# Pooled and convolved token mixing, routed top-two experts, layer norms

A Trainium2 kernel in raw Bass, and a series of changes to it. Each change is traced through the code, then its result is given.

The kernel projects 576 tokens, mixes them through pooling and convolution branches, projects back with a residual and a layer norm, and routes each token to two of 32 experts in four groups. Expert tiles of 64 slots run through a ring of three weight slots in `blocks`: the sync engine loads `w1`, `w3` and `w2`, the tensor engine gathers rows with one-hot matmuls and runs the expert, and the scalar and vector engines copy its results out of PSUM. GpSimd adds each tile's rows into `sums_dram` by indirect DMA, and further tiles run for experts that overflow. A last layer norm reads the sums back into `total`, writes `normed` and stores the rows. Every engine has its own instruction stream, and counting semaphores order all of them, including successive instructions on one engine.

## The inputs

The reference program's inputs, by name, type and shape:

~~~text
x_prompt: float32 [1, 512, 1024]
x_sample: float32 [8, 8, 1024]
state_pool: float32 [8, 15, 512]
state_conv: float32 [8, 2, 512]
w_in: float32 [1024, 2048]
w_pool_map: float32 [4, 128, 128]
pool_scale: float32 [512]
conv_w: float32 [3, 512]
w_out: float32 [1024, 1024]
ln1_g: float32 [1024]
ln1_b: float32 [1024]
w_group: float32 [1024, 4]
b_group: float32 [4]
w_expert: float32 [1024, 32]
b_expert: float32 [32]
w1: float32 [32, 1024, 512]
w3: float32 [32, 1024, 512]
w2: float32 [32, 512, 1024]
ln2_g: float32 [1024]
ln2_b: float32 [1024]
~~~

## The kernel

This version passes the check below. Parts that the changes do not touch are left out, as marked.

~~~python
from contextlib import ExitStack
import concourse.bass as bass
from concourse import mybir
F32 = mybir.dt.float32
BF16 = mybir.dt.bfloat16
I32 = mybir.dt.int32
ALU = mybir.AluOpType
ACT = mybir.ActivationFunctionType
AX = mybir.AxisListType
P = 128
D = 1024
KD = D // P
SEQ = 512
NB, NS = 8, 8
T = SEQ + NB * NS
HALF = T // 2
NT = 5
ROWS = [P, P, P, P, NB * NS]
DP = 512
NG = DP // P
HIST, CHIST = 15, 2
PV = HIST + SEQ
VEXT = PV + NB * (HIST + NS)
PU = CHIST + SEQ
UEXT = PU + NB * (CHIST + NS)
VTAIL = HIST * (1 + NB)
UTAIL = CHIST * (1 + NB)
EG, EPG = 4, 8
E = EG * EPG
NR = EG + E
F = 512
KF = F // P
SLOTS = 64
XTILES = (2 * T) // SLOTS
TILES = E + XTILES
NQ = (T - 1) // SLOTS
ALPHA = 2.0 ** 0.25
EPS = 1e-5
RING = 3
BLK = KD * F
FH = F // 2
DH = D // 2
KH = KD // 2
BH, BY, BX, BXT, BHT = range(5)
def build(nc, x_prompt, x_sample, state_pool, state_conv, w_in, w_pool_map, pool_scale, conv_w, w_out,
          ln1_g, ln1_b, w_group, b_group, w_expert, b_expert, w1, w3, w2, ln2_g, ln2_b,
          y_prompt, y_sample, pool_prompt, conv_prompt, pool_sample, conv_sample):
    ctx = ExitStack()
    with ctx:
        def sb(name, shape, dt=F32):
            return ctx.enter_context(nc.sbuf_tensor(name, shape, dt))
        def sem(name):
            return ctx.enter_context(nc.semaphore(name))
        sums_dram = nc.dram_tensor("expert_sums", (T + SLOTS, D), F32).ap()
        x_tok = sb("x_tok", [P, NT, D])
        blocks = sb("blocks", [P, 9, BLK])
        io = sb("io", [P, 6, D])
        equal = sb("equal", [P, 2 * NT, SLOTS])
        w_router = sb("w_router", [P, KD, NR])
        b_router = sb("b_router", [P, NR])
        ln1 = sb("ln1", [P, 2, D])
        ident = sb("ident", [P, P])
        before = sb("before", [P, P], BF16)
        ones = sb("ones", [P, P], BF16)
        iota = sb("iota", [P, SLOTS])
        rev = sb("rev", [P, EPG])
        edges = sb("edges", [P, NQ])
        tokval = sb("tokval", [P, NT])
        pad_row = sb("pad_row", [P, 1])
        chan = sb("chan", [P, NG, 4])
        w_map = sb("w_map", [P, NG, P])
        logits = sb("logits", [P, NT, NR])
        stats = sb("stats", [P, 2, 6])
        mv = sb("mv", [P, 2])
        rstd = sb("rstd", [P, NT, 2])
        std = sb("std", [P, 1])
        eps = sb("eps", [P, 2])
        gates = sb("gates", [P, NT, 2])
        rel = sb("rel", [P, 2 * NT])
        slot_row = sb("slot_row", [P, TILES], I32)
        slot_gate = sb("slot_gate", [P, TILES])
        scatter_idx = sb("scatter_idx", [P, 1], I32)
        extra = sb("extra", [1, XTILES + 1], I32)
        w1_slot = [blocks[:, b, :].rearrange("p (k f) -> p k f", k=KD) for b in (0, 3, 7)]
        w3_slot = [blocks[:, b, :].rearrange("p (k f) -> p k f", k=KD) for b in (1, 4, 8)]
        w2_slot = [blocks[:, b, :].rearrange("p (k d) -> p k d", k=KF) for b in (2, 5, 6)]
        w13_slot = [blocks[:, b:b + 2, :].rearrange("p m (k f) -> p m k f", k=KD) for b in (0, 3, 7)]
        ye = [io[:, u, :] for u in range(RING)]
        win_a = blocks[:, 7, :].rearrange("p (k c) -> p k c", k=KD)
        win_b = blocks[:, 8, :].rearrange("p (k c) -> p k c", k=KD)
# ... lines 91 to 119 left out
        def router_memory():
            areas = [[3 * D, 2 * NG * T], [2 * NG * T + D, 6 * D]]
            def take(*shape):
                n = 1
                for s in shape:
                    n *= s
                a = next(a for a in areas if a[0] + n <= a[1])
                a[0] += n
                v = io_flat[:, a[0] - n:a[0]]
                names = ["a", "b", "c", "d"][:len(shape)]
                if len(shape) > 1:
                    v = v.rearrange(f"p ({' '.join(names)}) -> p {' '.join(names)}",
                                    **dict(zip(names[1:], shape[1:])))
                return v
# ... lines 134 to 148 left out
        pos, quot, base, expert, tile_no, col = [take(NT * 2) for _ in range(6)]
        hot_col = io_flat[:, 0:640].rearrange("p (a c) -> p a c", a=10)
        hot_tile = io_flat[:, 640:640 + 10 * TILES].rearrange("p (a c) -> p a c", a=10)
        slot_val = io_flat[:, 1140:1140 + 20 * TILES].rearrange("p (a b c) -> p a b c", a=10, b=2)
        over = io_flat[:, 2140:2140 + XTILES * E].rearrange("p (a e) -> p a e", a=XTILES)
        over_n = take(XTILES)
        head = blocks[:, 0:3, :].rearrange("p a b -> p (a b)")
        total = head[:, 0:NT * D].rearrange("p (j d) -> p j d", j=NT)
        normed = head[:, NT * D:NT * 2 * D].rearrange("p (j d) -> p j d", j=NT)
        ln2 = head[:, NT * 2 * D:NT * 2 * D + 2 * D].rearrange("p (a d) -> p a d", a=2)
        ps = ctx.enter_context(nc.psum_tensor("ps", [P, 8, 512], F32))
        x_loaded = [sem(f"x_loaded{j}") for j in range(NT)]
        value_loaded = [sem(f"value_loaded{c}") for c in range(NG)]
        win_loaded = [sem(f"win_loaded{c}") for c in range(1, 4)]
        wout_loaded = [sem(f"wout_loaded{h}") for h in range(2)]
        rows_loaded = sem("rows_loaded")
        router_loaded = sem("router_loaded")
        ln1_loaded = sem("ln1_loaded")
# ... lines 167 to 169 left out
        x_turned = sem("x_turned")
        xT_act, xT_dve = sem("xT_act"), sem("xT_dve")
        rows_turned = sem("rows_turned")
        rows_kept = sem("rows_kept")
# ... lines 174 to 190 left out
        table_done, table_ready = sem("table_done"), sem("table_ready")
        extra_ready = sem("extra_ready")
        w1_loaded = [sem(f"w1_loaded{u}") for u in range(RING)]
        w3_loaded = [sem(f"w3_loaded{u}") for u in range(RING)]
        w2_loaded = [sem(f"w2_loaded{u}") for u in range(RING)]
        matched, rel_moved = sem("matched"), sem("rel_moved")
        hot_ready = sem("hot_ready")
        fetched, xe_kept = sem("fetched"), sem("xe_kept")
        xe_turned, xeT_ready = sem("xe_turned"), sem("xeT_ready")
        h_done, silu_ready, h_ready = sem("h_done"), sem("silu_ready"), sem("h_ready")
        h_turned, hT_ready = sem("h_turned"), sem("hT_ready")
        y_done, ylo_kept, yhi_kept = sem("y_done"), sem("ylo_kept"), sem("yhi_kept")
        index_ready, issued = sem("index_ready"), sem("issued")
        scattered = sem("scattered")
        ln2_loaded = sem("ln2_loaded")
        total_loaded = [sem(f"total_loaded{j}") for j in range(NT)]
        bias_ready, centred = sem("bias_ready"), sem("centred")
        gained = sem("gained")
        dve_out, pool_out = sem("dve_out"), sem("pool_out")
        out_stored = sem("out_stored")
        step = sem("step")
        block = ctx.enter_context(nc.Block())
        def wait(eng, semaphore, value):
            if not (isinstance(value, int) and value == 0):
                eng.wait_ge(semaphore, value)
        turn_banks = [4, 5, 0, 1, 2, 3, 4, 5, 2, 3]
        def token_rows(tensor_prompt, tensor_sample, j):
            if j < NT - 1:
                return tensor_prompt[0, j * P:(j + 1) * P, :]
            return tensor_sample.rearrange("b s d -> (b s) d")
        @block.sync
        def _(sp):
            win = w_in.rearrange("(p k) c -> p k c", k=KD)
            wout = w_out.rearrange("(j p) d -> p j d", p=P)
            def load_x(j):
                sp.dma_start(x_tok[0:ROWS[j], j, :], token_rows(x_prompt, x_sample, j)).then_inc(x_loaded[j], 16)
            def load_values(c):
                sp.dma_start(win_a[:, :, c * P:(c + 1) * P], win[:, :, c * P:(c + 1) * P]).then_inc(value_loaded[c], 16)
# ... lines 229 to 233 left out
            for c in range(1, NG):
                load_values(c)
            sp.dma_start(pool_rows[0:NB * HIST, :], state_pool.rearrange("b h c -> (b h) c")).then_inc(rows_loaded, 16)
            sp.dma_start(conv_rows[0:NB * CHIST, :], state_conv.rearrange("b h c -> (b h) c")).then_inc(rows_loaded, 16)
            sp.dma_start(chan_rows[0:3, :], conv_w).then_inc(rows_loaded, 16)
            sp.dma_start(chan_rows[3:4, :], pool_scale.rearrange("(a c) -> a c", a=1)).then_inc(rows_loaded, 16)
            sp.dma_start(w_map[:, :, :], w_pool_map.rearrange("g c e -> c g e")).then_inc(rows_loaded, 16)
            sp.dma_start(win_b, win[:, :, 2 * DP:3 * DP]).then_inc(win_loaded[0], 16)
            sp.dma_start(w_router[:, :, 0:EG], w_group.rearrange("(p k) c -> p k c", k=KD)).then_inc(router_loaded, 16)
            sp.dma_start(w_router[:, :, EG:NR], w_expert.rearrange("(p k) c -> p k c", k=KD)).then_inc(router_loaded, 16)
            sp.dma_start(b_router[:, 0:EG], b_group.partition_broadcast(P)).then_inc(router_loaded, 16)
            sp.dma_start(b_router[:, EG:NR], b_expert.partition_broadcast(P)).then_inc(router_loaded, 16)
            sp.wait_ge(rows_kept, 2)
            sp.dma_start(ln1[:, 0, :], ln1_g.partition_broadcast(P)).then_inc(ln1_loaded, 16)
            sp.dma_start(ln1[:, 1, :], ln1_b.partition_broadcast(P)).then_inc(ln1_loaded, 16)
            def load_w1(u, e):
                load_in(w1_slot[u], w1, e, w1_loaded[u])
            def load_w3(u, e):
                load_in(w3_slot[u], w3, e, w3_loaded[u])
            def load_in(slot, w, e, loaded):
                src = w[e] if isinstance(e, int) else w[bass.DynSlice(e, 1)].rearrange("e d f -> (e d) f")
                sp.dma_start(slot.rearrange("p (g c) f -> p g c f", g=2),
                             src.rearrange("(g p c) f -> p g c f", g=2, c=KH)).then_inc(loaded, 16)
            def load_w2(u, e):
                sp.dma_start(w2_slot[u], expert_w2(e)).then_inc(w2_loaded[u], 16)
            def expert_w2(e):
                src = w2[e] if isinstance(e, int) else w2[bass.DynSlice(e, 1)].rearrange("e f d -> (e f) d")
                return src.rearrange("(k p) d -> p k d", p=P)
# ... lines 262 to 265 left out
            sp.dma_start(win_a, win[:, :, 3 * DP:4 * DP]).then_inc(win_loaded[1], 16)
            load_w1(1, 1)
            load_w3(1, 1)
            sp.wait_ge(in_done, 8)
            sp.dma_start(win_b, win[:, :, DP:2 * DP]).then_inc(win_loaded[2], 16)
# ... lines 271 to 276 left out
            sp.wait_ge(tail_stored, 64)
            load_w2(1, 1)
            load_w2(2, 2)
            sp.wait_ge(out_done, 2 * NT - 1)
            load_w1(2, 2)
            load_w3(2, 2)
            def load_tile(u, seq, e):
                sp.wait_ge(h_done, seq - 2)
                load_w1(u, e)
                load_w3(u, e)
                sp.wait_ge(y_done, seq - 2)
                load_w2(u, e)
            with sp.Fori(1, E // RING) as n:
                for u in range(RING):
                    load_tile(u, n * RING + u, n * RING + u)
            for e in range(E // RING * RING, E):
                load_tile(e % RING, e, e)
            sp.wait_ge(extra_ready, 1)
            n_extra = sp.value_load(extra[0:1, XTILES:XTILES + 1], min_val=0, max_val=XTILES)
            with sp.If(n_extra > 0):
                sp.wait_ge(y_done, E - 2)
                e = sp.value_load(extra[0:1, 0:1], min_val=0, max_val=E - 1)
                load_w1(2, e)
                load_w3(2, e)
                load_w2(2, e)
            with sp.If(n_extra > 1):
                with sp.Fori(1, n_extra) as v:
                    sp.wait_ge(y_done, v + E)
                    e = sp.value_load(extra[0:1, bass.DynSlice(v, 1)], min_val=0, max_val=E - 1)
                    load_w1(2, e)
                    load_w3(2, e)
                    load_w2(2, e)
            sp.wait_ge(y_done, E - 1)
            sp.dma_start(ln2[:, 0, :], ln2_g.partition_broadcast(P)).then_inc(ln2_loaded, 16)
            sp.dma_start(ln2[:, 1, :], ln2_b.partition_broadcast(P)).then_inc(ln2_loaded, 16)
            sp.wait_ge(scattered, n_extra * 16 + 16 * E)
            for j in range(NT):
                r = ROWS[j]
                sp.dma_start(total[0:r, j], sums_dram[j * P:j * P + r]).then_inc(total_loaded[j], 16)
            for j in range(NT):
                if j % 2:
                    sp.wait_ge(pool_out, j // 2 + 1)
                else:
                    sp.wait_ge(dve_out, j // 2 + 1)
                sp.dma_start(token_rows(y_prompt, y_sample, j), normed[0:ROWS[j], j, :]).then_inc(out_stored, 16)
            sp.wait_ge(out_stored, 16 * NT)
        @block.tensor
        def _(pe):
            x_view = x_tok[:, :, :].rearrange("p j (q k) -> p j k q", k=KD)
            pe.wait_ge(consts_made, 1)
            def turn_x(j):
                r = ROWS[j]
                pe.wait_ge(x_loaded[j], 16)
                for h in range(2):
                    if j >= 3:
                        pe.wait_ge(xT_dve if h else xT_act, (1, 3)[j - 3])
                    b = turn_banks[(2 * j + h) ]
                    for i in range(4):
                        mm = pe.transpose(ps[:, b, i * r:(i + 1) * r], x_view[0:r, j, 4 * h + i, :], ident[0:r, 0:r])
                    mm.then_inc(x_turned, 1)
            for j in range(3):
                turn_x(j)
            def turn_rows():
                pe.wait_ge(rows_loaded, 80)
                for g in range(NG):
                    mm = pe.transpose(ps[:, 6, g * 120:(g + 1) * 120], pool_rows[0:120, g * P:(g + 1) * P],
                                      ident[0:120, 0:120])
                mm.then_inc(rows_turned, 1)
                for g in range(NG):
                    pe.transpose(ps[:, 7, g * 4:(g + 1) * 4], chan_rows[0:4, g * P:(g + 1) * P], ident[0:4, 0:4])
                    mm = pe.transpose(ps[:, 7, 16 + g * 16:32 + g * 16], conv_rows[0:16, g * P:(g + 1) * P],
                                      ident[0:16, 0:16])
                mm.then_inc(rows_turned, 1)
            def project(c):
                part, g = c // NG, c % NG
                if part == 0:
                    pe.wait_ge(value_loaded[g], 16)
                elif g == 0:
                    pe.wait_ge(win_loaded[part - 1], 16)
                if c in (2, 3) or 4 <= c < 10:
                    pe.wait_ge(in_act, c - 1)
                elif c >= 10:
                    pe.wait_ge(in_dve, c - 9)
                w = (win_a, win_b)[part % 2]
                for h in range(2):
                    if c == 0 and h:
                        turn_x(3)
                        turn_x(4)
                    if c == 0:
                        pe.wait_ge(xT_act, (3, NT)[h])
                        pe.wait_ge(xT_dve, (3, NT)[h])
                    for k in range(KD):
                        mm = pe.matmul(ps[:, 2 * (c % 2) + h, 0:HALF], w[:, k, g * P:(g + 1) * P],
                                       xT[:, k, h * HALF:(h + 1) * HALF], start=(k == 0), stop=(k == KD - 1))
                mm.then_inc(in_done, 1)
            def pool_map(g):
                pe.wait_ge(pooled_ready, g + 1)
                if g:
                    pe.wait_ge(map_kept, g)
                else:
                    pe.wait_ge(rows_kept, 2)
                for h in range(2):
                    mm = pe.matmul(ps[:, 6 + h, 0:HALF], w_map[:, g, :], pooled[:, h * HALF:(h + 1) * HALF],
                                   start=True, stop=True)
                mm.then_inc(map_done, 1)
            def turn_tail(tail, n):
                for g in range(NG):
                    pe.transpose(ps[0:n, 4, g * P:(g + 1) * P], tail[:, g, 0:n], ident[:, :])
                    mm = pe.transpose(ps[0:NB * n, 5, g * P:(g + 1) * P], tail[:, g, n:n + NB * n], ident[:, :])
                mm.then_inc(tail_turned, 1)
# ... lines 387 to 406 left out
            def out_project(h, j):
                o = h * (NT - 1) + j
                r = ROWS[j]
                if o >= 4:
                    pe.wait_ge(out_kept, o - 3)
                w = (win_a, win_b)[h]
                for k in range(KD):
                    mm = pe.matmul(ps[0:r, o % 4, :], mixT[:, k, j * P:j * P + r], w[:, k, :],
                                   start=(k == 0), stop=(k == KD - 1))
                mm.then_inc(out_done, 1)
            def out_project_samples():
                j, o = NT - 1, 2 * (NT - 1)
                pe.wait_ge(out_kept, o - 3)
                for k in range(KD):
                    for h in range(2):
                        mm = pe.matmul(ps[64 * h:64 * h + 64, o % 4, :], mixT[:, k, SEQ:T], (win_a, win_b)[h][:, k, :],
                                       start=(k == 0), stop=(k == KD - 1))
                mm.then_inc(out_done, 1)
# ... lines 425 to 437 left out
            def route(j):
                r = ROWS[j]
                pe.wait_ge(x1T_act, j + 1)
                pe.wait_ge(x1T_dve, j + 1)
                if j >= 2:
                    pe.wait_ge(logits_kept, j - 1)
                for k in range(KD):
                    mm = pe.matmul(ps[0:r, 6 + j % 2, 0:NR], x1T[:, k, 0:r], w_router[:, k, :],
                                   start=(k == 0), stop=(k == KD - 1))
                mm.then_inc(logits_done, 1)
# ... lines 448 to 474 left out
            def fetch(seq, i):
                pe.wait_ge(hot_ready, seq + 1)
                for j in range(NT):
                    for g in range(2):
                        mm = pe.matmul(ps[64 * g:64 * g + 64, BX, :], hot[i][:, j, :], x_tok[:, j, g * DH:(g + 1) * DH],
                                       start=(j == 0), stop=(j == NT - 1))
                mm.then_inc(fetched, 1)
            def turn_tile(seq):
                pe.wait_ge(xe_kept, seq + 1)
                v = xe.rearrange("p (q c) -> p c q", c=KH)
                for c in range(KH):
                    mm = pe.transpose(ps[:, BXT, c * P:(c + 1) * P], v[:, c, :], ident[:, :])
                mm.then_inc(xe_turned, 1)
            def hidden(u, n, seq):
                pe.wait_ge(w1_loaded[u], n * 16 + 16)
                pe.wait_ge(w3_loaded[u], n * 16 + 16)
                pe.wait_ge(xeT_ready, seq + 1)
                for k in range(KD):
                    x = xeT[:, k % KH, k // KH * SLOTS:(k // KH + 1) * SLOTS]
                    for g in range(2):
                        mm = pe.matmul(ps[64 * g:64 * g + 64, BH, :].rearrange("p (m f) -> p m f", m=2), x,
                                       w13_slot[u][:, :, k, g * FH:(g + 1) * FH], start=(k == 0), stop=(k == KD - 1))
                mm.then_inc(h_done, 1)
            def turn_hidden(seq):
                pe.wait_ge(h_ready, seq + 1)
                for c in range(2):
                    mm = pe.transpose(ps[:, BHT, c * P:(c + 1) * P], h_rows[:, c * P:(c + 1) * P], ident[:, :])
                mm.then_inc(h_turned, 1)
            def down(u, n, seq):
                pe.wait_ge(w2_loaded[u], n * 16 + 16)
                wait(pe, ylo_kept, seq)
                wait(pe, yhi_kept, seq)
                pe.wait_ge(hT_ready, seq + 1)
                for k in range(KF):
# ... lines 509 to 512 left out
            def tile(u, n, seq, following):
                hidden(u, n, seq)
                if following is not None:
                    fetch(seq + 1, following)
                turn_hidden(seq)
                if following is not None:
                    turn_tile(seq + 1)
                down(u, n, seq)
            def token_table():
                pe.wait_ge(table_rhs_ready, 1)
                for g in range(2):
                    for a in range(2 * NT):
                        mm = pe.matmul(ps[64 * g:64 * g + 64, 7, 0:2 * TILES], hot_col[:, a, :],
                                       slot_val[:, a, :, :].rearrange("p b c -> p (b c)"), start=(a == 0),
                                       stop=(a == 2 * NT - 1))
                mm.then_inc(table_done, 1)
# ... lines 529 to 538 left out
            with pe.Fori(1, E // RING) as n:
                for u in range(RING):
                    tile(u, n, n * RING + u, (u + 1) % RING)
            tile(0, E // RING, E - 2, 1)
            tile(1, E // RING, E - 1, None)
            pe.wait_ge(extra_ready, 1)
            n_extra = pe.value_load(extra[0:1, XTILES:XTILES + 1], min_val=0, max_val=XTILES)
            with pe.If(n_extra > 0):
                with pe.Fori(0, n_extra) as v:
                    fetch(v + E, 2)
                    turn_tile(v + E)
                    tile(2, v + E // RING, v + E, None)
        @block.scalar
        def _(act):
            def copy(out, in_, **kw):
                return nc.scalar.activation(out, in_, ACT.Copy, **kw)
            for j in range(NT):
                r = ROWS[j]
                act.wait_ge(x_turned, 2 * j + 1)
                copy(xT[:, 0:4, j * P:j * P + r],
                     ps[:, turn_banks[(2 * j) ], 0:4 * r].rearrange("p (k t) -> p k t", k=4)).then_inc(xT_act, 1)
            def keep_values(g):
                act.wait_ge(in_done, g + 1)
                if g >= 2:
                    act.wait_ge(pooled_ready, g - 1)
                    act.wait_ge(vtail_kept, g - 1)
                b = 2 * (g % 2)
                v = vext[g % 2]
                copy(v[:, HIST:HIST + HALF], ps[:, b, 0:HALF])
                copy(v[:, HIST + HALF:PV], ps[:, b + 1, 0:SEQ - HALF])
                copy(v[:, PV:VEXT].rearrange("p (b t) -> p b t", b=NB)[:, :, HIST:],
                     ps[:, b + 1, SEQ - HALF:HALF].rearrange("p (b t) -> p b t", b=NB)).then_inc(in_act, 1)
            def keep_map(g):
                act.wait_ge(map_done, g + 1)
                nc.scalar.activation(mixT[:, g, 0:HALF], ps[:, 6, 0:HALF], ACT.Identity, scale=chan[:, g, 3:4])
                nc.scalar.activation(mixT[:, g, HALF:T], ps[:, 7, 0:HALF], ACT.Identity,
                                     scale=chan[:, g, 3:4]).then_inc(map_kept, 1)
            def keep_c(g):
                act.wait_ge(in_done, NG + g + 1)
                b = 2 * (g % 2)
                copy(mixT[:, NG + g, 0:HALF], ps[:, b, 0:HALF])
                copy(mixT[:, NG + g, HALF:T], ps[:, b + 1, 0:HALF]).then_inc(in_act, 1)
            keep_values(0)
            keep_values(1)
# ... lines 583 to 602 left out
            act.wait_ge(tail_kept, 2)
            act.dma_start(conv_prompt[0], pooled[0:CHIST, 0:DP]).then_inc(tail_stored, 16)
            act.dma_start(conv_sample.rearrange("b h c -> (b h) c"), equal_flat[0:NB * CHIST, 0:DP]).then_inc(tail_stored, 16)
            def keep_x1T(j):
                r = ROWS[j]
                act.wait_ge(x1_turned, 2 * j + 1)
                if j:
                    act.wait_ge(logits_done, j)
                copy(x1T[:, 0:4, 0:r], ps[:, 4, 0:4 * r].rearrange("p (k t) -> p k t", k=4)).then_inc(x1T_act, 1)
            def deviation(n, r, eps_):
                act.wait_ge(var_ready, n + 1)
                nc.scalar.activation(std[0:r, :], mv[0:r, 1:2], ACT.Sqrt, bias=eps_[0:r, :]).then_inc(std_ready, 1)
# ... lines 615 to 628 left out
            def silu_of(seq):
                act.wait_ge(h_done, seq + 1)
                nc.scalar.activation(silu, ps[:, BH, 0:FH], ACT.Silu).then_inc(silu_ready, 1)
            def keep_xe(seq):
                act.wait_ge(fetched, seq + 1)
                copy(xe, ps[:, BX, :]).then_inc(xe_kept, 1)
            def keep_xeT(seq):
                act.wait_ge(xe_turned, seq + 1)
                copy(xeT, ps[:, BXT, :].rearrange("p (c s) -> p c s", c=KH)).then_inc(xeT_ready, 1)
            def keep_y(u, seq, left):
                wait(act, scattered, left * 16)
                act.wait_ge(y_done, seq + 1)
                copy(ye[u][0:SLOTS, 0:DH], ps[0:SLOTS, BY, :]).then_inc(ylo_kept, 1)
            def tile(u, seq, left):
                silu_of(seq)
                keep_xe(seq + 1)
                keep_xeT(seq + 1)
                keep_y(u, seq, left)
# ... lines 647 to 650 left out
            with act.Fori(1, E // RING) as n:
                for u in range(RING):
                    tile(u, n * RING + u, n * RING + (u - 2))
            tile(0, E - 2, E - 4)
            silu_of(E - 1)
            keep_y(1, E - 1, E - 3)
            act.wait_ge(extra_ready, 1)
            n_extra = act.value_load(extra[0:1, XTILES:XTILES + 1], min_val=0, max_val=XTILES)
            with act.If(n_extra > 0):
                with act.Fori(0, n_extra) as v:
                    keep_xe(v + E)
                    keep_xeT(v + E)
                    silu_of(v + E)
                    keep_y(2, v + E, v + E)
            for j in range(NT):
                r = ROWS[j]
                deviation(NT + j, r, eps[:, 1:2])
                if j % 2:
                    act.wait_ge(bias_ready, j // 2 + 1)
                    nc.scalar.activation(normed[0:r, j, :], total[0:r, j, :], ACT.Identity, bias=rstd[0:r, j, 1:2],
                                         scale=rstd[0:r, j, 0:1]).then_inc(centred, 1)
        @block.gpsimd
        def _(pool):
            g = nc.gpsimd
            g.memset(ident[:, :], 0.0).then_inc(fills_made, 1)
            g.memset(before[:, :], 1.0).then_inc(fills_made, 1)
            pool.wait_ge(fills_made, 2)
            g.affine_select(out=ident[:, :], in_=ident[:, :], compare_op=ALU.not_equal, fill=1.0, base=0,
                            pattern=[[-1, P]], channel_multiplier=1).then_inc(consts_made, 1)
            g.affine_select(out=before[:, :], in_=before[:, :], compare_op=ALU.is_gt, fill=0.0, base=0,
                            pattern=[[1, P]], channel_multiplier=-1)
            for i in range(2):
# ... lines 683 to 693 left out
            g.iota(tokval[:, :], [[P, NT]], base=1, channel_multiplier=1,
                   allow_small_or_imprecise_dtypes=True).then_inc(fills_made, 1)
            pool.wait_ge(fills_made, 4)
            g.memset(tokval[64:P, NT - 1:NT], 0.0).then_inc(consts_made, 1)
            pool.wait_ge(consts_made, 2)
            for c in range(NG):
                v = vext[c % 2]
                pool.wait_ge(in_act, c + 1)
                g.tensor_copy(vtail[:, c, 0:HIST], v[:, PV - HIST:PV])
                pool.wait_ge(pooled_ready, c + 1)
                g.tensor_copy(vtail[:, c, HIST:VTAIL].rearrange("p (b t) -> p b t", b=NB),
                              v[:, PV:VEXT].rearrange("p (b t) -> p b t", b=NB)[:, :, NS:]).then_inc(vtail_kept, 1)
            for c in range(NG):
                pool.wait_ge(in_dve, c + 1)
                v = vext[c % 2]
                g.tensor_copy(utail[:, c, 0:CHIST], v[:, PU - CHIST:PU])
                g.tensor_copy(utail[:, c, CHIST:UTAIL].rearrange("p (b t) -> p b t", b=NB),
                              v[:, PU:UEXT].rearrange("p (b t) -> p b t", b=NB)[:, :, NS:]).then_inc(utail_kept, 1)
            def add_outputs(u, seq):
                wait(pool, scattered, seq * 16)
                g.tensor_copy(scatter_idx[0:SLOTS, :],
                              slot_row[0:SLOTS, bass.DynSlice(seq, 1)]).then_inc(index_ready, 1)
                pool.wait_ge(index_ready, seq + 1)
                pool.wait_ge(ylo_kept, seq + 1)
                pool.wait_ge(yhi_kept, seq + 1)
                pool.sem_inc(issued, 1)
                g.indirect_dma_start(out=sums_dram[:, :],
                                     out_offset=bass.IndirectOffsetOnAxis(ap=scatter_idx[0:SLOTS, 0:1], axis=0),
                                     in_=ye[u][0:SLOTS, :], in_offset=None, bounds_check=last_row,
                                     oob_is_err=True, compute_op=ALU.add).then_inc(scattered, 16)
            last_row = pool.to_reg(T + SLOTS - 1)
            pool.wait_ge(table_ready, 1)
            pool.wait_ge(x1_stored, 16 * NT)
            for seq in range(RING):
                add_outputs(seq, seq)
            with pool.Fori(1, E // RING) as n:
                for u in range(RING):
                    add_outputs(u, n * RING + u)
            add_outputs(0, E - 2)
            add_outputs(1, E - 1)
            pool.wait_ge(extra_ready, 1)
            n_extra = pool.value_load(extra[0:1, XTILES:XTILES + 1], min_val=0, max_val=XTILES)
            with pool.If(n_extra > 0):
                with pool.Fori(0, n_extra) as v:
                    add_outputs(2, v + E)
            pool.wait_ge(ln2_loaded, 32)
            for i, j in enumerate(range(1, NT, 2)):
                row = normed[0:ROWS[j], j, :]
                pool.wait_ge(centred, i + 1)
                g.tensor_tensor(row, row, ln2[0:ROWS[j], 0, :], ALU.mult).then_inc(gained, 1)
                pool.wait_ge(gained, i + 1)
                g.tensor_tensor(row, row, ln2[0:ROWS[j], 1, :], ALU.add).then_inc(pool_out, 1)
        @block.vector
        def _(dve):
            v = nc.vector
            steps = [0]
            deviations = [0]
            def settled(ins):
                steps[0] += 1
                ins.then_inc(step, 1)
                dve.wait_ge(step, steps[0])
            v.memset(x_tok[ROWS[NT - 1]:P, NT - 1, :], 0.0).then_inc(tile_padded, 1)
            for j in range(NT):
                r = ROWS[j]
                dve.wait_ge(x_turned, 2 * j + 2)
                v.tensor_copy(xT[:, 4:8, j * P:j * P + r],
                              ps[:, turn_banks[(2 * j + 1) ], 0:4 * r].rearrange("p (k t) -> p k t", k=4)
                              ).then_inc(xT_dve, 1)
            dve.wait_ge(rows_turned, 1)
            v.tensor_copy(poolT, ps[:, 6, 0:480].rearrange("p (j t) -> p j t", j=NG)).then_inc(rows_kept, 1)
            dve.wait_ge(rows_turned, 2)
            v.tensor_copy(chan[:, :, :], ps[:, 7, 0:16].rearrange("p (j t) -> p j t", j=NG))
            v.tensor_copy(convT, ps[:, 7, 16:80].rearrange("p (j t) -> p j t", j=NG)).then_inc(rows_kept, 1)
            dve.wait_ge(rows_kept, 2)
            dve.wait_ge(fills_made, 3)
            settled(v.reciprocal(counts, counts))
            for c in range(NG):
                w = 2 << c
                val = vext[c % 2]
                sample = val[:, PV:VEXT].rearrange("p (b t) -> p b t", b=NB)
# ... lines 774 to 822 left out
            def residual(h, j):
                o = h * (NT - 1) + j
                dve.wait_ge(out_done, o + 1)
                if o == 0:
                    dve.wait_ge(xT_act, NT)
                x = x_tok[:, j, h * 512:(h + 1) * 512]
                return v.scalar_tensor_tensor(x, x, ALPHA, ps[:, o % 4, :], ALU.mult, ALU.add)
            def residual_samples():
                j, o = NT - 1, 2 * (NT - 1)
                dve.wait_ge(out_done, o + 1)
                for h in range(2):
                    x = x_tok[0:64, j, h * 512:(h + 1) * 512]
                    last = v.scalar_tensor_tensor(x, x, ALPHA, ps[64 * h:64 * h + 64, o % 4, :], ALU.mult, ALU.add)
                return last
            def deviation_of(row, r):
                v.bn_stats(stats[0:r, 0, :], row[:, 0:512])
                settled(v.bn_stats(stats[0:r, 1, :], row[:, 512:D]))
                settled(v.bn_aggr(mv[0:r, :], stats[0:r, :, :].rearrange("p a b -> p (a b)")))
                dve.sem_inc(var_ready, 1)
            def scale_of(r, scale):
                deviations[0] += 1
                dve.wait_ge(std_ready, deviations[0])
                settled(v.reciprocal(scale, std[0:r, :]))
# ... lines 846 to 855 left out
            def keep_x1T(j):
                r = ROWS[j]
                dve.wait_ge(x1_turned, 2 * j + 2)
                if j:
                    dve.wait_ge(logits_done, j)
                v.tensor_copy(x1T[:, 4:8, 0:r], ps[:, 5, 0:4 * r].rearrange("p (k t) -> p k t", k=4)).then_inc(x1T_dve, 1)
            def keep_logits(j):
                r = ROWS[j]
                dve.wait_ge(logits_done, j + 1)
                v.tensor_tensor(logits[0:r, j, :], ps[0:r, 6 + j % 2, 0:NR], b_router[0:r, :], ALU.add).then_inc(logits_kept, 1)
# ... lines 866 to 883 left out
            def choose(n_, src, largest, hot, tmp):
                wide = [P, NT, n_]
                settled(v.tensor_reduce(largest, src, AX.X, ALU.max))
                settled(v.tensor_tensor(tmp, src, largest.unsqueeze(2).to_broadcast(wide), ALU.is_equal))
                settled(v.tensor_tensor(tmp, tmp, rev[:, 0:n_].unsqueeze(1).to_broadcast(wide), ALU.mult))
                settled(v.tensor_reduce(best, tmp, AX.X, ALU.max))
                settled(v.tensor_tensor(hot, tmp, best.unsqueeze(2).to_broadcast(wide), ALU.is_equal))
# ... lines 891 to 911 left out
            A = 2 * NT
            def row(x, n):
                return x.unsqueeze(1).to_broadcast([P, n, x.shape[-1]])
            settled(v.tensor_tensor(prod, pick, row(iota[:, 0:E], A), ALU.mult))
            settled(v.tensor_reduce(expert, prod, AX.X, ALU.add))
# ... lines 917 to 920 left out
            settled(v.tensor_reduce(pos, prod, AX.X, ALU.add))
            settled(v.tensor_scalar(col, pos, float(SLOTS), 1.0e6, ALU.is_ge, ALU.mult))
            settled(v.scalar_tensor_tensor(base, expert, float(SLOTS), pos, ALU.mult, ALU.add))
            settled(v.tensor_tensor(rel[:, :], base, col, ALU.add))
            def match_slots(seq, used):
                wait(dve, fetched, used)
                wait(dve, hot_ready, seq)
                wait(dve, rel_moved, seq)
                v.tensor_tensor(equal[:, :, :], iota[:, :].unsqueeze(1).to_broadcast([P, A, SLOTS]),
                                rel[:, :].unsqueeze(2).to_broadcast([P, A, SLOTS]), ALU.is_equal).then_inc(matched, 1)
            def sum_choices(seq, i):
                dve.wait_ge(matched, seq + 1)
                both = equal[:, :, :].rearrange("p (n k) c -> p n k c", k=2)
                v.tensor_tensor(hot[i], both[:, :, 0, :], both[:, :, 1, :], ALU.add).then_inc(hot_ready, 1)
            def move_rel(seq):
                dve.wait_ge(matched, seq + 1)
                v.tensor_scalar(rel[:, :], rel[:, :], -float(SLOTS), None, ALU.add).then_inc(rel_moved, 1)
            def make_hot(seq, i, used):
                match_slots(seq, used)
                move_rel(seq)
                sum_choices(seq, i)
            make_hot(0, 0, 0)
            match_slots(1, 0)
            sum_choices(1, 1)
            dve.wait_ge(exp_ready, 2)
            settled(v.tensor_reduce(best, g_exp, AX.X, ALU.add))
# ... lines 947 to 992 left out
            def products(seq):
                dve.wait_ge(silu_ready, seq + 1)
                v.scalar_tensor_tensor(h_rows, silu, slot_gate[:, bass.DynSlice(seq, 1)], ps[:, BH, FH:2 * FH],
                                       ALU.mult, ALU.mult).then_inc(h_ready, 1)
            def keep_hT(seq):
                dve.wait_ge(h_turned, seq + 1)
                v.tensor_copy(hT, ps[:, BHT, 0:2 * P].rearrange("p (c s) -> p c s", c=2)).then_inc(hT_ready, 1)
            def keep_y(u, seq, left):
                wait(dve, scattered, left * 16)
                dve.wait_ge(y_done, seq + 1)
                v.tensor_copy(ye[u][0:SLOTS, DH:D], ps[64:64 + SLOTS, BY, :]).then_inc(yhi_kept, 1)
            def tile(u, seq, left, hot_too=True):
                products(seq)
                if hot_too:
                    make_hot(seq + 2, (u + 2) % RING, seq)
                keep_hT(seq)
                keep_y(u, seq, left)
            for seq in range(RING):
                tile(seq, seq, 0)
            with dve.Fori(1, E // RING) as n:
                for u in range(RING):
                    tile(u, n * RING + u, n * RING + (u - 2))
            tile(0, E - 2, E - 4, False)
            tile(1, E - 1, E - 3, False)
            n_extra = dve.value_load(extra[0:1, XTILES:XTILES + 1], min_val=0, max_val=XTILES)
            with dve.If(n_extra > 0):
                with dve.Fori(0, n_extra) as i:
                    make_hot(i + E, 2, i + E)
                    tile(2, i + E, i + E, False)
            for j in range(NT):
                r, row_j = ROWS[j], total[0:ROWS[j], j, :]
                scale, bias = rstd[0:r, j, 0:1], rstd[0:r, j, 1:2]
                dve.wait_ge(total_loaded[j], 16)
                deviation_of(row_j, r)
                if j % 2:
                    scale_of(r, scale)
                    v.scalar_tensor_tensor(bias, mv[0:r, 0:1], -1.0, scale, ALU.mult, ALU.mult).then_inc(bias_ready, 1)
                else:
                    if j == 0:
                        dve.wait_ge(ln2_loaded, 32)
                    v.scalar_tensor_tensor(row_j, row_j, mv[0:r, 0:1], ln2[0:r, 0, :], ALU.subtract, ALU.mult)
                    scale_of(r, scale)
                    v.scalar_tensor_tensor(normed[0:r, j, :], row_j, scale, ln2[0:r, 1, :], ALU.mult,
                                           ALU.add).then_inc(dve_out, 1)
_INS = ["x_prompt", "x_sample", "state_pool", "state_conv", "w_in", "w_pool_map", "pool_scale", "conv_w", "w_out",
        "ln1_g", "ln1_b", "w_group", "b_group", "w_expert", "b_expert", "w1", "w3", "w2", "ln2_g", "ln2_b"]
_OUTS = [(1, SEQ, D), (NB, NS, D), (1, HIST, DP), (1, CHIST, DP), (NB, HIST, DP), (NB, CHIST, DP)]
def kernel(**inputs):
    import numpy as np
    import concourse.bacc as bacc
    from concourse.bass_utils import run_bass_kernel_spmd
    nc = bacc.Bacc("TRN2", target_bir_lowering=False, num_devices=1)
    arrays, args = {}, []
    for name in _INS:
        a = np.ascontiguousarray(inputs[name])
        arrays[f"in_{name}"] = a
        args.append(nc.dram_tensor(f"in_{name}", a.shape, mybir.dt.from_np(a.dtype), kind="ExternalInput").ap())
    for i, shape in enumerate(_OUTS):
        args.append(nc.dram_tensor(f"out_{i}", shape, F32, kind="ExternalOutput").ap())
# ... lines 1052 to 1055 left out
~~~

## The check

Each version is built for the chip and then run in the instruction-level simulator with its race detector on. The run must end, and the outputs must be finite and agree with the reference within bounds. A version can fail by a data race (a PSUM bank conflict among them), a semaphore race, a deadlock, NaN or inf, wrong values, a read of memory that it has not written, or a refusal by the build. The simulator fills memory that was never written with NaN and refuses most reads of bytes that still belong to an earlier tile.

## Change 1, to the kernel above

~~~diff
--- before.py
+++ after.py
@@ -152,6 +152,7 @@
         slot_val = io_flat[:, 1140:1140 + 20 * TILES].rearrange("p (a b c) -> p a b c", a=10, b=2)
         over = io_flat[:, 2140:2140 + XTILES * E].rearrange("p (a e) -> p a e", a=XTILES)
         over_n = take(XTILES)
+        SHARED = 2
         head = blocks[:, 0:3, :].rearrange("p a b -> p (a b)")
         total = head[:, 0:NT * D].rearrange("p (j d) -> p j d", j=NT)
         normed = head[:, NT * D:NT * 2 * D].rearrange("p (j d) -> p j d", j=NT)
@@ -194,6 +195,7 @@
         w3_loaded = [sem(f"w3_loaded{u}") for u in range(RING)]
         w2_loaded = [sem(f"w2_loaded{u}") for u in range(RING)]
         matched, rel_moved = sem("matched"), sem("rel_moved")
+        loads_due = sem("loads_due")
         hot_ready = sem("hot_ready")
         fetched, xe_kept = sem("fetched"), sem("xe_kept")
         xe_turned, xeT_ready = sem("xe_turned"), sem("xeT_ready")
@@ -280,17 +282,27 @@
             sp.wait_ge(out_done, 2 * NT - 1)
             load_w1(2, 2)
             load_w3(2, 2)
-            def load_tile(u, seq, e):
+            def load_tile(u, n, seq):
+                b = (u - 1) % RING
+                before, own = (n + 1) * 16 if u else n * 16, (n + 1) * 16
                 sp.wait_ge(h_done, seq - 2)
-                load_w1(u, e)
-                load_w3(u, e)
+                sp.sem_inc(loads_due, 1)
+                sp.wait_ge(w3_loaded[b], before)
+                sp.sem_inc(loads_due, 1)
+                load_w1(u, seq)
+                sp.wait_ge(w2_loaded[b], before)
+                sp.sem_inc(loads_due, 1)
+                load_w3(u, seq)
                 sp.wait_ge(y_done, seq - 2)
-                load_w2(u, e)
+                sp.sem_inc(loads_due, 1)
+                sp.wait_ge(w1_loaded[u], own)
+                sp.sem_inc(loads_due, 1)
+                load_w2(u, seq)
             with sp.Fori(1, E // RING) as n:
                 for u in range(RING):
-                    load_tile(u, n * RING + u, n * RING + u)
+                    load_tile(u, n, n * RING + u)
             for e in range(E // RING * RING, E):
-                load_tile(e % RING, e, e)
+                load_tile(e % RING, e // RING, e)
             sp.wait_ge(extra_ready, 1)
             n_extra = sp.value_load(extra[0:1, XTILES:XTILES + 1], min_val=0, max_val=XTILES)
             with sp.If(n_extra > 0):
@@ -313,11 +325,11 @@
             for j in range(NT):
                 r = ROWS[j]
                 sp.dma_start(total[0:r, j], sums_dram[j * P:j * P + r]).then_inc(total_loaded[j], 16)
-            for j in range(NT):
-                if j % 2:
-                    sp.wait_ge(pool_out, j // 2 + 1)
+            for j in (0, 2, 1, 3, 4):
+                if j < SHARED:
+                    sp.wait_ge(pool_out, j + 1)
                 else:
-                    sp.wait_ge(dve_out, j // 2 + 1)
+                    sp.wait_ge(dve_out, j - SHARED + 1)
                 sp.dma_start(token_rows(y_prompt, y_sample, j), normed[0:ROWS[j], j, :]).then_inc(out_stored, 16)
             sp.wait_ge(out_stored, 16 * NT)
         @block.tensor
@@ -665,8 +677,8 @@
             for j in range(NT):
                 r = ROWS[j]
                 deviation(NT + j, r, eps[:, 1:2])
-                if j % 2:
-                    act.wait_ge(bias_ready, j // 2 + 1)
+                if j < SHARED:
+                    act.wait_ge(bias_ready, j + 1)
                     nc.scalar.activation(normed[0:r, j, :], total[0:r, j, :], ACT.Identity, bias=rstd[0:r, j, 1:2],
                                          scale=rstd[0:r, j, 0:1]).then_inc(centred, 1)
         @block.gpsimd
@@ -737,11 +749,11 @@
                 with pool.Fori(0, n_extra) as v:
                     add_outputs(2, v + E)
             pool.wait_ge(ln2_loaded, 32)
-            for i, j in enumerate(range(1, NT, 2)):
+            for j in range(SHARED):
                 row = normed[0:ROWS[j], j, :]
-                pool.wait_ge(centred, i + 1)
+                pool.wait_ge(centred, j + 1)
                 g.tensor_tensor(row, row, ln2[0:ROWS[j], 0, :], ALU.mult).then_inc(gained, 1)
-                pool.wait_ge(gained, i + 1)
+                pool.wait_ge(gained, j + 1)
                 g.tensor_tensor(row, row, ln2[0:ROWS[j], 1, :], ALU.add).then_inc(pool_out, 1)
         @block.vector
         def _(dve):
@@ -1024,7 +1036,7 @@
                 scale, bias = rstd[0:r, j, 0:1], rstd[0:r, j, 1:2]
                 dve.wait_ge(total_loaded[j], 16)
                 deviation_of(row_j, r)
-                if j % 2:
+                if j < SHARED:
                     scale_of(r, scale)
                     v.scalar_tensor_tensor(bias, mv[0:r, 0:1], -1.0, scale, ALU.mult, ALU.mult).then_inc(bias_ready, 1)
                 else:
~~~

The change adds waits on the weight semaphores, with `loads_due` increments, to `load_tile`, and hands rows below `SHARED` of the final normalisation to the scalar engine and GpSimd, the rest to the vector engine. Two things are to be checked: whether every count that `load_tile` waits for is reached by loads already issued, and whether `ln2` has landed before the vector engine reads it.

For `u` 1 and 2, `b` is the slot of the tile just before and `before` is `(n + 1) * 16`; for `u` 0 it is slot 2 and `n * 16`. Each slot has one load ahead of the loop, as `pe.wait_ge(w1_loaded[u], n * 16 + 16)` counts. Slots below `u` have therefore had `n + 1` loads and slot 2, seen from `u` 0, has had `n`: 160 at tile 30, and 176 on slot 0 at tile 31. `own` counts the `load_w1(u, seq)` of the same call. All these DMAs are already issued, so every wait ends.

Rows 0 and 1 each raise `bias_ready`, `centred` and `pool_out` once and rows 2 to 4 each raise `dve_out` once, so the waits at `j + 1` and `j - SHARED + 1` stand for their own rows.

The vector engine reads `ln2` for rows 2 to 4, in a branch where `if j == 0:` never holds. What orders it is `dve.wait_ge(total_loaded[j], 16)`. The `ln2` loads and row 2's load each have 128 outermost partitions, so all use 16 engines, and `ln2` is issued first. The Trainium skill's page "DMA: Bandwidth & Descriptors" says that an engine's semaphore increment lands only after all its earlier writes. A count of 16 therefore means that `ln2` has landed.

Verdict: it passes the check.

Result: the version passed the check.

## Change 2, to the kernel above

~~~diff
--- before.py
+++ after.py
@@ -924,7 +924,6 @@
             settled(v.tensor_tensor(rel[:, :], base, col, ALU.add))
             def match_slots(seq, used):
                 wait(dve, fetched, used)
-                wait(dve, hot_ready, seq)
                 wait(dve, rel_moved, seq)
                 v.tensor_tensor(equal[:, :, :], iota[:, :].unsqueeze(1).to_broadcast([P, A, SLOTS]),
                                 rel[:, :].unsqueeze(2).to_broadcast([P, A, SLOTS]), ALU.is_equal).then_inc(matched, 1)
~~~

The change removes the wait on `hot_ready` from `match_slots`, leaving the waits on `fetched` and `rel_moved`. Two things are to be checked: whether `sum_choices` has finished reading `equal` before the next `match_slots` overwrites it, and whether the waits that remain still order the writes and reads of `rel` and `hot`.

`make_hot(0, 0, 0)` issues three vector instructions: `match_slots` writes `equal`, `move_rel` changes `rel`, and `sum_choices` reads both halves of `equal` into `hot[0]` and raises `hot_ready` to 1. The next call, `match_slots(1, 0)`, writes all of `equal` again. Its `used` is 0, so `wait` skips `fetched`, and what remains is `rel_moved` at 1. That increment comes from `move_rel(0)`, which is issued before `sum_choices(0, 0)`, so it says nothing about the later instruction. Queue order is no substitute, since the drain after a vector instruction is a start-to-start gap and no fence.

The other buffers keep their order. `move_rel` waits for `matched` at `seq + 1` before it writes `rel`, and the next match waits for `rel_moved`. In the tile loop, `hot[(u + 2) % RING]` was last read by the fetch of tile `seq - 1`, which `fetched` at `seq` covers.

The second write of `equal` thus has nothing between it and the first `sum_choices` still reading the same buffer, which is a data race.

Verdict: it fails with a data race.

Result: the version failed with a data race.

~~~text
RaceCondition: Single-core race (core 0)
WRITE(equal) without proper synchronization with prior op READ(equal) which is DVE instruction #172, but this WRITE is only synchronized with DVE instructions through #171.
Prior Instruction I-2143 : DVE TensorTensor wait:S[matched]>=1 out=[dt.float32@ln1_set+1024:[[2048, 128], [1, 320]]] in=[dt.float32@equal_set:[[640, 128], [128, 5], [1, 64]], dt.float32@equal_set+64:[[640, 128], [128, 5], [1, 64]]] op=AluOpType.add  update:S[hot_ready]++1
Current Instruction I-2145 : DVE TensorTensor wait:S[rel_moved]>=1 out=[dt.float32@equal_set:[[640, 128], [1, 640]]] in=[dt.float32@iota_set:[[64, 128], [0, 10], [1, 64]], dt.float32@rel_set:[[10, 128], [1, 10], [0, 64]]] op=AluOpType.is_equal  update:S[matched]++1
~~~

## Change 3, on top of change 1

~~~diff
--- before.py
+++ after.py
@@ -677,8 +677,8 @@
             for j in range(NT):
                 r = ROWS[j]
                 deviation(NT + j, r, eps[:, 1:2])
-                if j < SHARED:
-                    act.wait_ge(bias_ready, j + 1)
+                if j % 2:
+                    act.wait_ge(bias_ready, j // 2 + 1)
                     nc.scalar.activation(normed[0:r, j, :], total[0:r, j, :], ACT.Identity, bias=rstd[0:r, j, 1:2],
                                          scale=rstd[0:r, j, 0:1]).then_inc(centred, 1)
         @block.gpsimd
@@ -1040,7 +1040,7 @@
                     scale_of(r, scale)
                     v.scalar_tensor_tensor(bias, mv[0:r, 0:1], -1.0, scale, ALU.mult, ALU.mult).then_inc(bias_ready, 1)
                 else:
-                    if j == 0:
+                    if j == SHARED:
                         dve.wait_ge(ln2_loaded, 32)
                     v.scalar_tensor_tensor(row_j, row_j, mv[0:r, 0:1], ln2[0:r, 0, :], ALU.subtract, ALU.mult)
                     scale_of(r, scale)
~~~

The change makes the scalar engine centre the odd rows, waiting for `bias_ready` at `j // 2 + 1`, and moves the vector engine's wait on `ln2_loaded` to row `SHARED`. Two things are to be checked: whether the rows the scalar engine writes in `normed` are those GpSimd finishes, and whether each `bias_ready` wait covers the `rstd` entries that its activation reads.

The scalar engine now writes `normed` for rows 1 and 3, raising `centred` to 1 and 2. GpSimd still runs `for j in range(SHARED):`, rows 0 and 1. Row 0 of `normed` is centred by neither engine, because for rows below `SHARED` the vector engine computes the statistics, a scale and a bias and writes nothing to `normed`. That is one fault, but GpSimd touches row 0 only after `centred` reaches 1, when the scalar engine's row 1 activation has ended.

The vector engine raises `bias_ready` to 1 for row 0 and to 2 for row 1. The scalar engine's row 1 waits for `j // 2 + 1`, which is 1. Its order is: Sqrt for row 1, raising `std_ready`; then the activation, let through by row 0's bias, reading `rstd[0:r, 1, 0:1]` and `rstd[0:r, 1, 1:2]`.

The vector engine waits for that same Sqrt in `scale_of` and only then writes row 1's `scale` with `v.reciprocal`, and its bias after that. The activation's read and the reciprocal's write of `rstd` both follow the Sqrt with nothing between them, so they race, before GpSimd starts on row 0.

Verdict: it fails with a data race.

Result: the version failed with a data race.

~~~text
RaceCondition: Single-core race (core 0)
WRITE(rstd) without proper synchronization with prior op READ(rstd) which is Activation instruction #193, but this WRITE is only synchronized with Activation instructions through #192.
Prior Instruction I-1649 : ACT Activation wait:S[bias_ready]>=1 out=[dt.float32@blocks_set+6144:[[36864, 128], [1, 1024]]] in=[dt.float32@blocks_set+1024:[[36864, 128], [1, 1024]], dt.float32@rstd_set+3:[[10, 128], [1, 1]], dt.float32@rstd_set+2:[[10, 128], [1, 1]], 0] func=ActivationFunctionType.Identity  update:S[centred]++1
Current Instruction I-2467 : DVE Reciprocal wait:S[std_ready]>=7 out=[dt.float32@rstd_set+2:[[10, 128], [1, 1]]] in=[dt.float32@std_set:[[1, 128], [1, 1]]]  update:S[step]++1
~~~

## Change 4, on top of change 1

~~~diff
--- before.py
+++ after.py
@@ -282,27 +282,17 @@
             sp.wait_ge(out_done, 2 * NT - 1)
             load_w1(2, 2)
             load_w3(2, 2)
-            def load_tile(u, n, seq):
-                b = (u - 1) % RING
-                before, own = (n + 1) * 16 if u else n * 16, (n + 1) * 16
+            def load_tile(u, seq, e):
                 sp.wait_ge(h_done, seq - 2)
-                sp.sem_inc(loads_due, 1)
-                sp.wait_ge(w3_loaded[b], before)
-                sp.sem_inc(loads_due, 1)
-                load_w1(u, seq)
-                sp.wait_ge(w2_loaded[b], before)
-                sp.sem_inc(loads_due, 1)
-                load_w3(u, seq)
+                load_w1(u, e)
+                load_w3(u, e)
                 sp.wait_ge(y_done, seq - 2)
-                sp.sem_inc(loads_due, 1)
-                sp.wait_ge(w1_loaded[u], own)
-                sp.sem_inc(loads_due, 1)
-                load_w2(u, seq)
+                load_w2(u, e)
             with sp.Fori(1, E // RING) as n:
                 for u in range(RING):
-                    load_tile(u, n, n * RING + u)
+                    load_tile(u, n * RING + u, n * RING + u)
             for e in range(E // RING * RING, E):
-                load_tile(e % RING, e // RING, e)
+                load_tile(e % RING, e, e)
             sp.wait_ge(extra_ready, 1)
             n_extra = sp.value_load(extra[0:1, XTILES:XTILES + 1], min_val=0, max_val=XTILES)
             with sp.If(n_extra > 0):
@@ -1040,7 +1030,7 @@
                     scale_of(r, scale)
                     v.scalar_tensor_tensor(bias, mv[0:r, 0:1], -1.0, scale, ALU.mult, ALU.mult).then_inc(bias_ready, 1)
                 else:
-                    if j == 0:
+                    if j == SHARED:
                         dve.wait_ge(ln2_loaded, 32)
                     v.scalar_tensor_tensor(row_j, row_j, mv[0:r, 0:1], ln2[0:r, 0, :], ALU.subtract, ALU.mult)
                     scale_of(r, scale)
~~~

The change returns `load_tile` to its earlier form without the weight-semaphore waits and `loads_due` increments, and moves the vector engine's wait on `ln2_loaded` to row `SHARED`. Two things are to be checked: whether the `h_done` and `y_done` waits alone keep each load off a slot still being read, and whether the `ln2_loaded` wait precedes the vector engine's first read of `ln2`.

`load_w1(u, e)` and `load_w3(u, e)` overwrite the pair that `hidden` reads through `w13_slot[u]`; the last tile there is `seq - 3`. `hidden` raises `h_done` once per tile on its last matmul, and matmuls complete in program order, so `h_done` at `seq - 2` covers tiles 0 to `seq - 3`. `load_w2` waits for `y_done` at `seq - 2`, counted once per tile as `keep_y` does with `seq + 1`, so the second product of tile `seq - 3` is done too. Those tiles had themselves waited for `w1_loaded[u]`, `w3_loaded[u]` and `w2_loaded[u]`, so each slot's previous load has landed and one load per semaphore is in flight. The three slots use different block numbers. These two waits suffice, and nothing awaits `loads_due`.

With `SHARED` at 2, rows 0 and 1 on the vector engine compute their statistics, `scale` and `bias` and read no `ln2`. Row 2 is the first in the `else` branch, and `if j == SHARED:` holds there. The wait for 32, the sum of two loads of 16, stands ahead of the instruction reading `ln2[0:r, 0, :]`, and rows 3 and 4 follow it.

Verdict: it passes the check.

Result: the version passed the check.

## Change 5, on top of change 1

~~~diff
--- before.py
+++ after.py
@@ -749,11 +749,11 @@
                 with pool.Fori(0, n_extra) as v:
                     add_outputs(2, v + E)
             pool.wait_ge(ln2_loaded, 32)
-            for j in range(SHARED):
+            for i, j in enumerate(range(1, NT, 2)):
                 row = normed[0:ROWS[j], j, :]
-                pool.wait_ge(centred, j + 1)
+                pool.wait_ge(centred, i + 1)
                 g.tensor_tensor(row, row, ln2[0:ROWS[j], 0, :], ALU.mult).then_inc(gained, 1)
-                pool.wait_ge(gained, j + 1)
+                pool.wait_ge(gained, i + 1)
                 g.tensor_tensor(row, row, ln2[0:ROWS[j], 1, :], ALU.add).then_inc(pool_out, 1)
         @block.vector
         def _(dve):
@@ -1040,7 +1040,7 @@
                     scale_of(r, scale)
                     v.scalar_tensor_tensor(bias, mv[0:r, 0:1], -1.0, scale, ALU.mult, ALU.mult).then_inc(bias_ready, 1)
                 else:
-                    if j == 0:
+                    if j == SHARED:
                         dve.wait_ge(ln2_loaded, 32)
                     v.scalar_tensor_tensor(row_j, row_j, mv[0:r, 0:1], ln2[0:r, 0, :], ALU.subtract, ALU.mult)
                     scale_of(r, scale)
~~~

The change makes GpSimd apply `ln2` to the odd rows of `normed`, and moves the vector engine's wait on `ln2_loaded` to row `SHARED`. Two things are to be checked: whether the rows GpSimd takes after each `centred` count are the ones the scalar engine has written, and whether each `pool_out` count the sync engine awaits stands for the row it then stores.

The scalar engine keeps `if j < SHARED:`, so it writes `normed` row 0 and raises `centred` to 1, then row 1 and raises it to 2. GpSimd now takes row 1 first and waits for `centred` at `i + 1`, which is 1. That count stands for row 0. The scalar engine's activation into row 1 waits for `bias_ready` at 2, a count from the vector engine that owes nothing to GpSimd. GpSimd's multiply reads and writes `normed` row 1 in place, and the activation writes the same row, with no semaphore between the two. The multiply can take old bytes of `blocks`, and the activation can overwrite its product: a data race on row 1.

The stores hold a second fault. The sync engine stores row 0 after `pool_out` reaches 1, which now stands for row 1, so row 0 would leave without its gain and bias; row 1's store waits for 2, which stands for row 3. `pool_out` reaches 1 only after the multiply and the add on row 1, so GpSimd's side of the conflict over that row comes first. The moved `ln2_loaded` wait stands before row 2 and is sound.

Verdict: it fails with a data race.

Result: the version failed with a data race.

~~~text
RaceCondition: Single-core race (core 0)
WRITE(blocks) without proper synchronization with prior op WRITE(blocks) which is Pool instruction #105, but this WRITE is only synchronized with Pool instructions through #103.
Prior Instruction I-1842 :  PL TensorTensor wait:S[centred]>=1 out=[dt.float32@blocks_set+6144:[[36864, 128], [1, 1024]]] in=[dt.float32@blocks_set+6144:[[36864, 128], [1, 1024]], dt.float32@blocks_set+10240:[[36864, 128], [1, 1024]]] op=AluOpType.mult  update:S[gained]++1
Current Instruction I-1651 : ACT Activation wait:S[bias_ready]>=2 out=[dt.float32@blocks_set+6144:[[36864, 128], [1, 1024]]] in=[dt.float32@blocks_set+1024:[[36864, 128], [1, 1024]], dt.float32@rstd_set+3:[[10, 128], [1, 1]], dt.float32@rstd_set+2:[[10, 128], [1, 1]], 0] func=ActivationFunctionType.Identity  update:S[centred]++1
~~~

## Change 6, on top of change 1

~~~diff
--- before.py
+++ after.py
@@ -677,8 +677,8 @@
             for j in range(NT):
                 r = ROWS[j]
                 deviation(NT + j, r, eps[:, 1:2])
-                if j < SHARED:
-                    act.wait_ge(bias_ready, j + 1)
+                if j % 2:
+                    act.wait_ge(bias_ready, j // 2 + 1)
                     nc.scalar.activation(normed[0:r, j, :], total[0:r, j, :], ACT.Identity, bias=rstd[0:r, j, 1:2],
                                          scale=rstd[0:r, j, 0:1]).then_inc(centred, 1)
         @block.gpsimd
@@ -1036,7 +1036,7 @@
                 scale, bias = rstd[0:r, j, 0:1], rstd[0:r, j, 1:2]
                 dve.wait_ge(total_loaded[j], 16)
                 deviation_of(row_j, r)
-                if j < SHARED:
+                if j % 2:
                     scale_of(r, scale)
                     v.scalar_tensor_tensor(bias, mv[0:r, 0:1], -1.0, scale, ALU.mult, ALU.mult).then_inc(bias_ready, 1)
                 else:
~~~

The change makes the scalar and vector engines split the final normalisation by odd and even rows, while GpSimd and the stores keep the split at `SHARED`. Two things are to be checked: whether the rows GpSimd takes after `centred` are the rows the scalar engine wrote in `normed`, and whether each `pool_out` or `dve_out` count awaited by a store stands for that row.

The scalar engine centres row 1 and then row 3, and the vector engine finishes rows 0, 2 and 4 itself. GpSimd takes row 0 after `centred` reaches 1, which stands for row 1. Row 0 was already finished by the vector engine before it raised `bias_ready` for row 1, so the access is ordered, but the gain and bias are applied a second time. Row 3 gets neither. These are wrong values, seen only when outputs are compared.

The stores run `for j in (0, 2, 1, 3, 4):`. Row 0 waits for `pool_out` at 1, raised by GpSimd's add on row 0. Row 2 comes next and waits for `dve_out` at `j - SHARED + 1`, which is 1. The vector engine raises `dve_out` to 1 at row 0 and to 2 at row 2.

The way through `pool_out`, `centred` and `bias_ready` reaches back only to the vector engine's row 1. Its final write of `normed` row 2 comes after that, and no count the sync engine has seen covers it, so the store's read of row 2 races with that write.

Verdict: it fails with a data race.

Result: the version failed with a data race.

~~~text
RaceCondition: Single-core race (core 0)
READ(blocks) without proper synchronization with prior op WRITE(blocks) which is DVE instruction #419, but this READ is only synchronized with DVE instructions through #413. The current op is SDMA packets on HWDGE queue of SP (qSPDynamicHW) engines 0,1,2,3,4,5,6,7,8,9,10,11,12,13,14,15 (#132 on engine 0).
Prior Instruction I-2483 : DVE TensorScalarPtr wait:S[step]>=118 out=[dt.float32@blocks_set+7168:[[36864, 128], [1, 1024]]] in=[dt.float32@blocks_set+2048:[[36864, 128], [1, 1024]], dt.float32@rstd_set+4:[[10, 128], [1, 1]], dt.float32@blocks_set+11264:[[36864, 128], [1, 1024]]] op0=AluOpType.mult reverse0=False op1=AluOpType.add reverse1=False apply_transpose=False is_tensor_scalar_addr=False is_scalar_tensor_tensor=True is_tensor_tensor_scan=False negate_second_output=False  update:S[dve_out]++1
[cut]
~~~
